# A change to a kernel

A Trainium2 kernel in raw Bass. Each change is traced through the code before it is run; then its result is given, and at the end why.

## The inputs

From the reference program:

~~~python
D_MODEL = 1024
BATCH = 1
SEQ = 512
DEPTH = 2
CHUNK = 64
MIX_WIDTH = D_MODEL
GMLP_WIDTH = MIX_WIDTH // 2
GMLP_GROUPS = 4
GMLP_GROUP_DIM = GMLP_WIDTH // GMLP_GROUPS
GMLP_BLOCK = 128
DIFF_WIDTH = MIX_WIDTH - GMLP_WIDTH
DIFF_HEADS = 4
DIFF_VDIM = DIFF_WIDTH // DIFF_HEADS
DIFF_QK_DIM = DIFF_VDIM // 2
ROPE_THETA = 10000.0
QBLK = 128
FFN_HIDDEN = int(math.ceil(8 * D_MODEL / 3 / 256)) * 256
Q_WIDTH = DIFF_HEADS * 2 * DIFF_QK_DIM
K_WIDTH = DIFF_HEADS * 2 * DIFF_QK_DIM
IN_WIDTH = 2 * GMLP_WIDTH + Q_WIDTH + K_WIDTH + DIFF_WIDTH
NORM_EPS = 1e-6
NEG_INF = -1e30
kernel_name = "hybrid_gmlp_diffattn_sandwich"
_drawn_inputs = setup_inputs
def setup_inputs(seed: int = 0) -> dict:
    key = jax.random.key(seed)
    ks = jax.random.split(key, 24)
    f32 = jnp.float32
    nrm = lambda k, shape, scale: jax.random.normal(k, shape, f32) * scale
    gain = lambda k, shape: 1.0 + 0.05 * jax.random.normal(k, shape, f32)
    return {
        "x": jax.random.normal(ks[0], (BATCH, SEQ, D_MODEL), f32),
        "pre_mix_g": gain(ks[1], (DEPTH, D_MODEL)),
        "w_in": nrm(ks[2], (DEPTH, D_MODEL, IN_WIDTH), D_MODEL ** -0.5),
        "gmlp_ln_g": gain(ks[3], (DEPTH, GMLP_WIDTH)),
        "gmlp_ln_b": nrm(ks[4], (DEPTH, GMLP_WIDTH), 0.02),
        "gmlp_ws": nrm(ks[5], (DEPTH, GMLP_GROUPS, GMLP_BLOCK, GMLP_BLOCK), GMLP_BLOCK ** -0.5),
        "gmlp_b": gain(ks[6], (DEPTH, GMLP_GROUPS, GMLP_BLOCK)),
        "lambda_q1": nrm(ks[7], (DEPTH, DIFF_QK_DIM), 0.1),
        "lambda_k1": nrm(ks[8], (DEPTH, DIFF_QK_DIM), 0.1),
        "lambda_q2": nrm(ks[9], (DEPTH, DIFF_QK_DIM), 0.1),
        "lambda_k2": nrm(ks[10], (DEPTH, DIFF_QK_DIM), 0.1),
        "subln_g": gain(ks[11], (DEPTH, DIFF_VDIM)),
        "w_out": nrm(ks[12], (DEPTH, MIX_WIDTH, D_MODEL), MIX_WIDTH ** -0.5),
        "post_mix_g": gain(ks[13], (DEPTH, D_MODEL)),
        "pre_ffn_g": gain(ks[14], (DEPTH, D_MODEL)),
        "w_gate_up": nrm(ks[15], (DEPTH, D_MODEL, 2 * FFN_HIDDEN), D_MODEL ** -0.5),
        "w_down": nrm(ks[16], (DEPTH, FFN_HIDDEN, D_MODEL), FFN_HIDDEN ** -0.5),
        "post_ffn_g": gain(ks[17], (DEPTH, D_MODEL)),
    }
def setup_inputs(seed=0):
    import zlib
    import numpy as np
    out = dict(_drawn_inputs(seed))
    spreads = {}
    factors = {'gmlp_ln_b': 5.784, 'lambda_q2': 3.848}
    for name, (base, spread) in spreads.items():
        noise = np.random.default_rng([zlib.crc32(name.encode()), seed]).standard_normal(out[name].shape)
        drawn = base * np.exp(spread * noise) if base else spread * noise
        out[name] = __import__('jax').numpy.asarray(drawn.astype(out[name].dtype))
    for name, factor in factors.items():
        out[name] = (out[name] * factor).astype(out[name].dtype)
    return out
~~~

## The kernel

This version passes the check below. Parts that the changes do not touch are left out, as marked.

~~~python
import math
from contextlib import ExitStack
import numpy as np
import concourse.bass as bass
from concourse import mybir
F32 = mybir.dt.float32
F32R = mybir.dt.float32r
BF16 = mybir.dt.bfloat16
ALU = mybir.AluOpType
ACT = mybir.ActivationFunctionType
AX_X = mybir.AxisListType.X
P = 128
EPS = 1e-6
NEG_INF = -1e30
def trunk(nc, x, pre_mix_g, w_in, gmlp_ln_g, gmlp_ln_b, gmlp_ws, gmlp_b, lambda_q1, lambda_k1, lambda_q2,
          lambda_k2, subln_g, w_out, post_mix_g, pre_ffn_g, w_gate_up, w_down, post_ffn_g, rope, out):
    L, D, IN = w_in.shape
    S = x.shape[1]
    FF = w_down.shape[1]
    KT = D // P
    ST = S // P
    G = gmlp_ws.shape[1]
    H = G
    HD = lambda_q1.shape[1]
    CH = 64
    FT = FF // P
    SCALE = HD ** -0.5
    NS = H * ST
    HALF = D // 2
    U0, V0, Q0, K0, A0 = 0, G * P, 2 * G * P, 3 * G * P, 4 * G * P
    assert L == 2 and (S, ST, KT, IN, FT) == (512, 4, 2 * G, 5 * G * P, 22) and 2 * HD == P
    C_VG, C_QK, C_VA, C_QK2, C_U, C_OUT, C_GU = 0, 2, 4, 6, 8, 10, 14
    C_DOWN = C_GU + FT
# ... lines 34 to 39 stand in the diff
    QK_BANKS = [4, 5, 6, 7, 0, 1, 0, 1]
    LN_G, LN_B, SUBLN, NPAR = 0, 4, 8, 9
    LAM_INIT = [0.8 - 0.6 * math.exp(-0.3 * l) for l in range(L)]
    ctx = ExitStack()
    with ctx:
        def sb(name, shape, dt=F32, stack=ctx):
# ... lines 46 to 52 stand in the diff
        w_hi = sb("w_hi", [P, 2, 2, CE], F32R)
        w_lo = sb("w_lo", [P, 2, 2, CE], F32R)
        with ExitStack() as mixers:
            v_gate = sb("v_gate", [P, ST, G * P], stack=mixers)
            v_att = sb("v_att", [P, ST, H * P], stack=mixers)
            swap = sb("swap", [P, 2, S], stack=mixers)
            scratch = sb("scratch", [P, 2, D], stack=mixers)
            attnT = sb("attnT", [P, 2048], stack=mixers)
            k_rot = sb("k_rot", [P, H, S], stack=mixers)
            uT = sb("uT", [P, G, S], stack=mixers)
            o_rows = sb("o_rows", [P, ST, H * P], stack=mixers)
            ws = sb("ws", [P, G, P], stack=mixers)
            trig = sb("trig", [P, 2, S], stack=mixers)
            ya_hi = sb("ya_hi", [P, G, S], F32R, mixers)
            wsT = sb("wsT", [P, G, P], stack=mixers)
            g_bias = sb("g_bias", [P, G, P], stack=mixers)
            add_t = sb("add_t", [P, G, P], stack=mixers)
            q_rot = sb("q_rot", [P, H, S], stack=mixers)
            ya_lo = sb("ya_lo", [P, G, S], F32R, mixers)
# ... lines 72 to 79 stand in the diff
        par = sb("par", [P, L, NPAR + 1])
        neg_lam = sb("neg_lam", [P, L])
# ... lines 82 to 107 left out
        par_rows = o_rows[:, 0, 0:P]
        lam_in = o_rows[:, 1, 0:4 * L * HD].rearrange("p (v l d) -> p v l d", v=4, l=L)
        lam_prod = o_rows[:, 2, 0:2 * L * HD].rearrange("p (v l d) -> p v l d", v=2, l=L)
# ... lines 111 to 122 stand in the diff
        gain0_spread = sem("gain0_spread")
        gpost_landed = sem("gpost_landed")
# ... lines 125 to 136 left out
        w_hi_ready = sem("w_hi_ready")
        w_ready = sem("w_ready")
        w_done = sem("w_done")
# ... lines 140 to 142 left out
        xn_ready = sem("xn_ready")
        xn_turned = sem("xn_turned")
        xg_hi_ready = sem("xg_hi_ready")
        xg_ready = sem("xg_ready")
# ... lines 147 to 155 left out
        x_ready = sem("x_ready")
# ... lines 157 to 195 left out
        gm_ready = sem("gm_ready")
        gm_added = sem("gm_added")
# ... lines 198 to 222 stand in the diff
            return t.rearrange("p (k c) -> p k c", k=KT)
        def wide(t):
# ... lines 225 to 229 left out
        def col_half(r):
            return slice(r * P, (r + 1) * P)
        block = ctx.enter_context(nc.Block())
        def weights_of(l, c, h):
# ... lines 234 to 238 left out
            if c < C_U:
                col, head = QK_TILES[2 * (c - C_QK if c < C_VA else c - C_QK2 + 2) + h]
                return tall, w_in_v[l, :, :, col + head * P:col + (head + 1) * P]
            if c < C_OUT:
                col = U0 + (2 * (c - C_U) + h) * P
                return tall, w_in_v[l, :, :, col:col + P]
            if c < C_GU:
                half, part = divmod(c - C_OUT, 2)
                k = 4 * part + 2 * h
                return wide, w_out_v[l, :, k:k + 2, half * HALF:(half + 1) * HALF]
            if c < C_DOWN:
                col = (c - C_GU) * P + h * FF
                return tall, w_gu_v[l, :, :, col:col + P]
            half, k = divmod(4 * (c - C_DOWN) + 2 * h, FT)
            return wide, w_dn_v[l, :, k:k + 2, half * HALF:(half + 1) * HALF]
        @block.sync
        def _(sp):
            x_view = x[0].rearrange("(r p) d -> r p d", p=P)
# ... lines 257 to 263 stand in the diff
                for h in range(2):
                    load_half(l, c, h)
            def load_gain(dst, src, landed):
                sp.dma_start(dst, src.partition_broadcast(P)).then_inc(landed, 16)
            def load_tables(l):
                sp.dma_start(trig[:, :, :], rope.rearrange("t p s -> p t s")).then_inc(tables_landed, 16)
                sp.dma_start(ws[:, :, :], gmlp_ws[l].rearrange("g t s -> t g s")).then_inc(tables_landed, 16)
                sp.dma_start(g_bias[:, :, :], gmlp_b[l].partition_broadcast(P)).then_inc(tables_landed, 16)
            def load_x(r):
                sp.dma_start(x_rows[:, r, :], x_view[r]).then_inc(x_landed[r], 16)
# ... lines 274 to 287 left out
            for n, v in enumerate((lambda_q1, lambda_q2, lambda_k1, lambda_k2)):
                sp.dma_start(lam_in[:, n, :, :], v.partition_broadcast(P)).then_inc(lam_landed, 16)
            for l in range(L):
# ... lines 291 to 293 left out
                else:
                    load(l, 0)
                    load(l, 1)
                    load(l, 2)
                    sp.wait_ge(w_done, upto(l - 1, LAST, 1))
                    load_tables(l)
                load(l, 3)
                load(l, 4)
# ... lines 302 to 314 stand in the diff
                d = slice(half * HALF, (half + 1) * HALF)
                sp.wait_ge(x_ready, 8 * (2 * L - 1) + n + 1)
                sp.dma_start(out[0, r * P:(r + 1) * P, d], x_rows[:, r, d]).then_inc(out_stored, 16)
            sp.wait_ge(out_stored, 16 * 2 * ST)
        @block.gpsimd
        def _(pool):
            tt = nc.gpsimd.tensor_tensor
# ... lines 322 to 325 left out
            def low(l, c, h):
                hi, lo = high_low(l, c, h)
                pool.wait_ge(w_hi_ready, upto(l, c, h))
                for piece in (slice(0, CE // 2), slice(CE // 2, CE)):
                    last = tt(lo[:, piece], raw_half(l, c, h)[:, piece], hi[:, piece].bitcast(F32), ALU.subtract)
                last.then_inc(w_ready, 1)
            def gated(l, g):
                pool.wait_ge(gm_added, G * l + g + 1)
                pool.wait_ge(u_gelu, G * l + g + 1)
                u = uT[:, g, :].rearrange("p (n t) -> p n t", n=ST)
                tt(u, u, v_gate[:, :, g * P:(g + 1) * P], ALU.mult).then_inc(ya_mul, 1)
# ... lines 337 to 342 stand in the diff
                        low(l, c, h)
                gated(l, 0)
                gated(l, 1)
                low(l, C_OUT + 1, 0)
# ... lines 347 to 349 left out
                gated(l, 3)
# ... lines 351 to 357 stand in the diff
        def _(pe):
            mm, tr = nc.tensor.matmul, nc.tensor.transpose
            def product(o, stat, mov, first, last):
                mm(o, stat[0], mov[0], start=first, stop=False)
                mm(o, stat[1], mov[0], start=False, stop=False)
                return mm(o, stat[0], mov[1], start=False, stop=last)
            def turn_rows(group, r):
                for half in range(2):
                    pe.wait_ge(xn_ready, 8 * group + 2 * r + half + 1)
                    for k in range(4):
                        at = half * HALF + k * P
# ... lines 369 to 375 stand in the diff
                                   (xg_hi[:, k, cols], xg_lo[:, k, cols]), k == 0, k == KT - 1)
                return last
# ... lines 378 to 384 stand in the diff
                return last
            def value_rows(l, c, c0, rows, into, row_ready, row_done, halves=range(2)):
                for h in halves:
                    k0 = 4 * (c - c0) + 2 * h
                    for r in rows:
# ... lines 390 to 394 left out
                        if rows[-1] == ST - 1 and r == ST - 1:
                            last.then_inc(w_done, 1)
# ... lines 397 to 457 left out
            def qk_half(l, n, ks):
# ... lines 459 to 467 left out
                if ks[-1] == KT - 1:
                    last.then_inc(w_done, 1)
            def u_half(l, t, ks):
# ... lines 471 to 476 left out
                if ks[-1] == KT - 1:
                    last.then_inc(w_done, 1)
            def y_left(r):
                cols = col_half(r)
                return lambda k: ((ya_hi[:, k, cols], ya_lo[:, k, cols]) if k < G else
                                  (xg_hi[:, k, cols], xg_lo[:, k, cols]))
            def out_k(l, k):
# ... lines 484 to 488 left out
                for r in (2, 3, 0, 1) if k == 0 else range(ST):
                    if k == 0 and r == 2:
# ... lines 491 to 497 stand in the diff
                        last.then_inc(w_done, 1)
                    elif k == KT - 1:
                        last.then_inc(y_a_done, 1)
# ... lines 501 to 507 stand in the diff
                        last.then_inc(w_done, 1)
                    elif k == KT - 1:
                        last.then_inc(y_b_done, 1)
# ... lines 511 to 521 stand in the diff
                half, k = divmod(4 * (c - C_DOWN) + 2 * h, FT)
                last = wide_part(l, c, h, 4 * half + r, hid_left(r), range(k, k + 2), 0, FT - 1)
                if r == last_row:
                    last.then_inc(w_done, 1)
                elif k + 2 == FT:
                    last.then_inc(y_b_done if half else y_a_done, 1)
# ... lines 528 to 541 left out
            for l in range(L):
                group = 2 * l
                def gate_row_ready(c, r):
                    pe.wait_ge(xg_ready, 8 * group + 2 * r + c - C_VG + 1)
# ... lines 546 to 666 left out
                for k in range(5, KT):
                    out_k(l, k)
                group = 2 * l + 1
                for r in range(2):
# ... lines 671 to 698 stand in the diff
                    down_rows(l, r)
                if l < L - 1:
# ... lines 701 to 706 left out
        def _(act):
            fn = nc.scalar.activation
            act.dma_start(gpre_row, pre_mix_g[0:1, :]).then_inc(gain0_landed, 16)
            def high(l, c, h):
                n = NC * l + c
                act.wait_ge(raw_landed[n % 2][h], 16 * (n // 2 + 1))
                if home[l, c] is None:
                    if c == C_GU:
# ... lines 715 to 722 stand in the diff
                    high(l, c, h)
            def root_of_row(group, r):
                fn(junk[:, :], x_rows[:, r, :], ACT.Square, accum_out=ssq_x[:, r:r + 1]).then_inc(ssq_x_ready, 1)
                act.wait_ge(ssq_x_ready, ST * group + r + 1)
                fn(root_x[:, r:r + 1], ssq_x[:, r:r + 1], ACT.Sqrt, scale=1.0 / D, bias=eps[:, :])\
                    .then_inc(root_x_ready, 1)
            def xg_high(group, r, halves=range(2)):
                for half in halves:
                    act.wait_ge(xn_turned, 8 * group + 2 * r + half + 1)
                    fn(xg_hi[:, 4 * half:4 * half + 4, col_half(r)], b_tr[4 * half + r][:, :, :], ACT.Copy)\
                        .then_inc(xg_hi_ready, 1)
            def square_a(b, l, r):
                if r < ST - 1:
                    act.wait_ge(y_a_done, 3 * b + r + 1)
                else:
                    act.wait_ge(w_done, upto(l, C_OUT + 1, 1) if b % 2 == 0 else upto(l, C_DOWN + 5, 0))
                if r >= 2:
                    act.wait_ge(ssq_a_ready, ST * b + r - 1)
                fn(junk[:, r % 2 * HALF:(r % 2 + 1) * HALF], bank[r][:, :], ACT.Square, accum_out=ssq_a[:, r:r + 1]).then_inc(ssq_a_ready, 1)
            def root_of_branch(b, l, r):
                if r < ST - 1:
                    act.wait_ge(y_b_done, 3 * b + r + 1)
                else:
                    act.wait_ge(w_done, upto(l, C_OUT + 3, 1) if b % 2 == 0 else upto(l, LAST, 1))
                if r == 0:
                    act.wait_ge(ssq_a_ready, ST * (b + 1))
                fn(junk[:, 0:HALF], bank[4 + r][:, :], ACT.Square, accum_out=ssq_b[:, r:r + 1])\
                    .then_inc(ssq_b_ready, 1)
                if r == 0:
                    act.wait_ge(bias_a_ready, b + 1)
# ... lines 753 to 758 stand in the diff
                    if r == 2:
                        xg_high(group, 0)
                    if r == ST - 1:
                        both_high(*second)
# ... lines 763 to 765 left out
                    act.wait_ge(x_ready, 8 * b + 2 * r + 2)
# ... lines 767 to 787 left out
            for l in range(L):
                def gate_gelu(r):
                    if r < ST - 1:
                        act.wait_ge(vg_done, 3 * l + r + 1)
                    else:
                        act.wait_ge(w_done, upto(l, C_VG + 1, 1))
                    if r == 0:
                        act.wait_ge(w_done, upto(l, C_VG, 1))
                    fn(v_gate[:, r, :], bank[r][:, :], ACT.Gelu).then_inc(vg_gelu, 1)
# ... lines 797 to 955 left out
                both_high(l, 13)
# ... lines 957 to 974 stand in the diff
                        for r in range(ST):
# ... lines 976 to 982 left out
        def _(dve):
            tt, ts, stt, copy = (nc.vector.tensor_tensor, nc.vector.tensor_scalar, nc.vector.scalar_tensor_tensor,
# ... lines 985 to 987 left out
            def norm_row(group, r):
# ... lines 989 to 991 left out
                for half in range(2):
                    d = slice(half * HALF, (half + 1) * HALF)
                    if group == 0:
                        dve.wait_ge(gain0_spread, half + 1)
                    stt(xn[:, r % 2, d], x_rows[:, r, d], rs_x[:, r:r + 1],
                        gpre[:, d] if group else bank[3 + 4 * half][:, :], ALU.mult, ALU.mult)\
                        .then_inc(xn_ready, 1)
            def xg_low(group, r):
                for half in range(2):
                    t = slice(4 * half, 4 * half + 4)
                    dve.wait_ge(xg_hi_ready, 8 * group + 2 * r + half + 1)
                    tt(xg_lo[:, t, col_half(r)], b_tr[4 * half + r][:, :, :], xg_hi[:, t, col_half(r)].bitcast(F32),
                       ALU.subtract).then_inc(xg_ready, 1)
            def gain_a(b):
                dve.wait_ge(gpost_landed, 16 * (b + 1))
                for r in range(ST):
                    dve.wait_ge(ssq_a_ready, ST * b + r + 1)
                    tt(bank[r][:, :], bank[r][:, :], gpost[:, 0:HALF], ALU.mult).then_inc(y_a_gained, 1)
                ts(bias_a[:, :], ssq_a[:, :], 1.0 / D, EPS, ALU.mult, ALU.add).then_inc(bias_a_ready, 1)
            def residual(b, r):
                dve.wait_ge(ssq_b_ready, ST * b + r + 1)
                tt(bank[4 + r][:, :], bank[4 + r][:, :], gpost[:, HALF:D], ALU.mult).then_inc(y_b_gained, 1)
                dve.wait_ge(root_y_ready, ST * b + r + 1)
# ... lines 1015 to 1020 stand in the diff
                stt(x_rows[:, r, HALF:D], bank[4 + r][:, :], rs_y[:, r:r + 1], x_rows[:, r, HALF:D], ALU.mult, ALU.add)\
                    .then_inc(x_ready, 1)
# ... lines 1023 to 1045 left out
            tt(lam_prod, lam_in[:, 0:2, :, :], lam_in[:, 2:4, :, :], ALU.mult).then_inc(lam_steps, 1)
            dve.wait_ge(lam_steps, 1)
            nc.vector.tensor_reduce(lam_sum[:, :, :], lam_prod, AX_X, ALU.add).then_inc(lam_ready, 1)
            for l in range(L):
                def rotate(n):
                    col, h = QK_TILES[n]
# ... lines 1052 to 1189 left out
                scale_head(H - 1)
# ... lines 1191 to 1206 stand in the diff
                    gain_a(2 * l + 1)
                    for r in range(ST):
# ... lines 1209 to 1235 left out
~~~

## The check

Each version is built for the chip and then run in the instruction-level simulator with its race detector on. The run must end, and the outputs must be finite and agree with the reference within bounds. A version can fail by a data race, a semaphore race, a deadlock, NaN or inf, wrong values, a read of memory that it has not written, or a refusal by the build. The simulator fills memory that was never written with NaN and refuses most reads of bytes that still belong to an earlier tile. The race detector takes semaphore waits and drains, with what follows from them, as order. Queue order serves between TensorE's matmuls and transposes, except in the row-tile case below; on another engine it does not order a compute instruction's write after an earlier compute instruction's read, whatever the distance. It also counts as data races, when nothing orders them, two engines on one PSUM bank and 32-partition quadrant, reads included; two matmuls from different row tiles of one tiling mode into one bank and quadrant; and two Pool instructions in which different Q7 cores both read or both write the same 16 partitions, the cores being counted from each operand's start partition. A wait on an engine's compute instruction covers its earlier compute instructions. Most reads of SBUF or PSUM bytes last written under another tensor's name are refused, padding included.

## Change 1, to the kernel above

~~~diff
--- before.py
+++ after.py
@@ -34,6 +34,11 @@
     NC = C_DOWN + 2 * FT // 4
     CE = 1024
     LAST = NC - 1
+    F0 = 2
+    B11, T1, B21, T3, T4, T2, B22 = range(7)
+    SLOTS, SE = 8, 512
+    SETS = [(0, 4, 6), (1, 5, 7)]
+    T_BANKS = {T1: 2, T2: 3}
     SC_BANKS = [(2, 3), (4, 5)]
     T_BANK, O_BANK = 6, 7
     QK_TILES = [(K0, 0), (Q0, 0), (K0, 1), (Q0, 1), (K0, 2), (Q0, 2), (K0, 3), (Q0, 3)]
@@ -46,7 +51,11 @@
             return stack.enter_context(nc.sbuf_tensor(name, shape, dt))
         def sem(name):
             return ctx.enter_context(nc.semaphore(name))
-        x_rows = sb("x_rows", [P, ST, D])
+        with ExitStack() as rows:
+            x_rows = sb("x_rows", [P, ST, D], stack=rows)
+            gpost = sb("gpost", [P, D], stack=rows)
+            gpre = sb("gpre", [P, D], stack=rows)
+        s_part = sb("s_part", [P, 6, 4, 256], F32R)
         xg_hi = sb("xg_hi", [P, KT, S], F32R)
         xg_lo = sb("xg_lo", [P, KT, S], F32R)
         raw = sb("raw", [P, 2, 2, CE])
@@ -72,8 +81,7 @@
         hid_hi = sb("hid_hi", [P, FT, S], F32R)
         hid_lo = sb("hid_lo", [P, FT, S], F32R)
         silu_t = sb("silu_t", [P, 4, S])
-        gpost = sb("gpost", [P, D])
-        gpre = sb("gpre", [P, D])
+        m1 = sb("m1", [P, 256])
         junk = sb("junk", [P, D], BF16)
         ident = sb("ident", [P, P])
         ones = sb("ones", [P, P])
@@ -111,12 +119,25 @@
         lam_sum = o_rows[:, 3, 0:2 * L].rearrange("p (v l) -> p v l", v=2)
         lam_exp = o_rows[:, 3, 64:64 + 2 * L].rearrange("p (v l) -> p v l", v=2)
         lam_d = o_rows[:, 3, 128:128 + L]
+        x_kept = attnT.rearrange("p (r h q) -> p r h q", r=2, h=2)
+        s3_full = o_rows
+        c11_u = silu_t[:, 2, :]
+        u_sum = silu_t[:, 3, :]
+        left, right = slice(0, 256), slice(256, 512)
+        A_PARTS = {"A11": (xg_hi[:, 0:4, left], xg_lo[:, 0:4, left]),
+                   "A12": (xg_hi[:, 4:8, left], xg_lo[:, 4:8, left]),
+                   "A22": (xg_hi[:, 4:8, right], xg_lo[:, 4:8, right]),
+                   "S4": (xg_hi[:, 0:4, right], xg_lo[:, 0:4, right]),
+                   "S3": (s_part[:, 0, :, :], s_part[:, 1, :, :]),
+                   "S2": (s_part[:, 2, :, :], s_part[:, 3, :, :]),
+                   "S1": (s_part[:, 4, :, :], s_part[:, 5, :, :])}
         def attn_t(n, k):
             at = AT_AT[n % ST] + k * P
             return attnT[:, at:at + P]
         banks = ctx.enter_context(nc.psum_tensor("banks", [P, 8, 512], F32))
         bank = [banks[:, i, :] for i in range(8)]
         b_tr = [bank[i][:, :].rearrange("p (r q) -> p r q", r=ST) for i in range(8)]
+        x_spill = nc.dram_tensor("x_spill", [S, D], F32)
         x_landed = [sem(f"x_landed{r}") for r in range(ST)]
         raw_landed = [[sem(f"raw_landed{b}{h}") for h in range(2)] for b in range(2)]
         gain0_landed = sem("gain0_landed")
@@ -198,25 +219,83 @@
         ya_mul = sem("ya_mul")
         ya_hi_ready = sem("ya_hi_ready")
         ya_ready = sem("ya_ready")
+        x_spilled = sem("x_spilled")
+        x_back = sem("x_back")
+        x_summed = sem("x_summed")
+        s_added = sem("s_added")
+        s_hi_ready = sem("s_hi_ready")
+        s_ready = sem("s_ready")
+        s_low_ready = sem("s_low_ready")
+        t_added = sem("t_added")
+        t_ready = sem("t_ready")
+        m1_copied = sem("m1_copied")
+        c11_u_ready = sem("c11_u_ready")
+        u_ready = sem("u_ready")
+        c2_ready = sem("c2_ready")
+        c12_ready = sem("c12_ready")
         silu_done = sem("silu_done")
         prod_done = sem("prod_done")
         hid_hi_ready = sem("hid_hi_ready")
         hid_ready = sem("hid_ready")
-        def upto(l, c, h):
-            return 2 * (NC * l + c) + h + 1
-        home, before, taken = {}, {}, [None, None]
+        def blocks(c):
+            return C_GU + F0 <= c < C_DOWN
+        def count(l, c, i, n_blocks):
+            return sum(n_blocks if blocks(m) else 2 for m in range(NC)) * l + \
+                sum(n_blocks if blocks(m) else 2 for m in range(c)) + i + 1
+        def upto(l, c, i):
+            return count(l, c, i, 7)
+        def low_upto(l, c, i):
+            return count(l, c, i, 5)
+        def s_upto(l, j, name):
+            return 8 * l + 2 * ("S3", "S2", "S1", "S4").index(name) + j + 1
+        def s_hi_upto(l, j, name):
+            return 8 * l + 2 * ("S3", "S1", "S2", "S4").index(name) + j + 1
+        def s_full(j, name):
+            return {"S3": s3_full[:, j, :], "S2": bank[6 + j], "S1": bank[2 + j], "S4": x_kept[:, j, 1, :]}[name]
+        LOW_OF = {B11: 0, B21: 1, T3: 2, T4: 3, B22: 4}
+        T_LOW_OF = {T1: 0, T2: 1}
+        NB = FT - F0
+        def t_upto(l, f, n, each):
+            return each * (NB * l + f - F0) + n + 1
+        home, before, ring, taken = {}, {}, {}, [[None] * 2, [None] * 2]
+        turn_of = 0
         for l in range(L):
+            slots = None
             for c in range(NC):
                 if c == C_GU or (l and c == C_VG):
                     home[l, c] = None
+                elif blocks(c):
+                    if slots is None:
+                        slots = [taken[s // 4][s % 4 // 2] for s in range(SLOTS)]
+                        first_slot = 4 * (turn_of % 2)
+                    for i in range(7):
+                        s = (first_slot + 7 * (c - C_GU - F0) + i) % SLOTS
+                        ring[l, c, i] = s, slots[s]
+                        slots[s] = upto(l, c, i)
+                    if c == C_DOWN - 1:
+                        taken = [[max(slots[4 * b + 2 * h:4 * b + 2 * h + 2]) for h in range(2)] for b in range(2)]
+                        turn_of += NB * 7 % SLOTS // 4
                 else:
-                    b = sum(1 for v in home.values() if v is not None) % 2
-                    home[l, c], before[l, c], taken[b] = b, taken[b], (l, c)
+                    b = turn_of % 2
+                    home[l, c], before[l, c] = b, taken[b]
+                    taken[b] = [upto(l, c, h) for h in range(2)]
+                    turn_of += 1
         def high_low(l, c, h):
             if home[l, c] is not None:
                 return w_hi[:, home[l, c], h, :], w_lo[:, home[l, c], h, :]
             f = 2 * h + (FT - 4 if c == C_GU else 0)
             return [t[:, f:f + 2, :].rearrange("p k s -> p (k s)") for t in (hid_hi, hid_lo)]
+        def factor(l, f, i):
+            s, _ = ring[l, C_GU + f, i]
+            return [t.rearrange("p b h (u c) -> p (b h u) c", u=2)[:, s, :] for t in (w_hi, w_lo)]
+        def block_raw(l, f, row, col):
+            return raw_half(l, C_GU + f, col)[:, row * SE:(row + 1) * SE]
+        def t_place(l, f, i):
+            if i == T3:
+                return block_raw(l, f, 0, 1)
+            if i == T4:
+                return block_raw(l, f, 1, 0)
+            return bank[T_BANKS[i]]
         def raw_half(l, c, h):
             return raw[:, (NC * l + c) % 2, h, :]
         def tall(t):
@@ -257,7 +336,8 @@
             def load_half(l, c, h):
                 n = NC * l + c
                 if n >= 2:
-                    sp.wait_ge(w_ready, upto(0, n - 2, h))
+                    m, d = divmod(n - 2, NC)
+                    sp.wait_ge(w_ready, low_upto(m, d, LOW_OF[B22 if h else T4] if blocks(d) else h))
                 view, src = weights_of(l, c, h)
                 sp.dma_start(view(raw_half(l, c, h)), src).then_inc(raw_landed[n % 2][h], 16)
             def load(l, c):
@@ -302,13 +382,20 @@
                 sp.wait_ge(xn_ready, 8 * (2 * l + 1))
                 load_gain(gpost[:, :], post_mix_g[l], gpost_landed)
                 load_gain(gpre[:, :], pre_ffn_g[l], gpre_landed)
-                for c in range(5, 20):
+                for c in range(5, C_GU + F0 + 1):
                     load(l, c)
-                sp.wait_ge(xn_ready, 8 * (2 * l + 2))
+                for r in range(ST):
+                    sp.wait_ge(x_ready, 16 * l + 2 * r + 2)
+                    sp.dma_start(x_spill[r * P:(r + 1) * P, :], x_rows[:, r, :]).then_inc(x_spilled, 16)
+                for c in range(C_GU + F0 + 1, C_DOWN + 2):
+                    load(l, c)
+                sp.wait_ge(w_done, upto(l, C_DOWN - 1, B22))
+                for r in range(ST):
+                    sp.dma_start(x_rows[:, r, :], x_spill[r * P:(r + 1) * P, :]).then_inc(x_back, 16)
                 load_gain(gpost[:, :], post_ffn_g[l], gpost_landed)
                 if l < L - 1:
                     load_gain(gpre[:, :], pre_mix_g[l + 1], gpre_landed)
-                for c in range(20, NC):
+                for c in range(C_DOWN + 2, NC):
                     load(l, c)
             for n in range(2 * ST):
                 r, half = divmod(n, 2)
@@ -337,6 +424,18 @@
             def gated_low(l, g):
                 pool.wait_ge(ya_hi_ready, G * l + g + 1)
                 tt(ya_lo[:, g, :], uT[:, g, :], ya_hi[:, g, :].bitcast(F32), ALU.subtract).then_inc(ya_ready, 1)
+            def factor_low(l, f, i):
+                hi, lo = factor(l, f, i)
+                full = {B11: block_raw(l, f, 0, 0), B21: block_raw(l, f, 1, 0),
+                        B22: block_raw(l, f, 1, 1)}.get(i) if i in (B11, B21, B22) else t_place(l, f, i)
+                pool.wait_ge(w_hi_ready, upto(l, C_GU + f, i))
+                tt(lo, full, hi.bitcast(F32), ALU.subtract).then_inc(w_ready, 1)
+            def s_low(l, j, name):
+                hi, lo = A_PARTS[name]
+                at = slice(j * P, (j + 1) * P)
+                pool.wait_ge(s_hi_ready, s_hi_upto(l, j, name))
+                tt(lo[:, :, at], s_full(j, name).rearrange("p (k q) -> p k q", k=4), hi[:, :, at].bitcast(F32),
+                   ALU.subtract).then_inc(s_low_ready, 1)
             for l in range(L):
                 for c in range(C_OUT + 1):
                     for h in range(2):
@@ -351,7 +450,30 @@
                 gated_low(l, 2)
                 gated_low(l, 3)
                 low(l, C_OUT + 1, 1)
-                for c in range(C_OUT + 2, NC):
+                for c in range(C_OUT + 2, C_GU + 1):
+                    for h in range(2):
+                        low(l, c, h)
+                for r in range(2):
+                    pool.wait_ge(xg_ready, 8 * (2 * l + 1) + 2 * r + 2)
+                    for half in range(2):
+                        t = slice(4 * half, 4 * half + 4)
+                        last = tt(x_kept[:, r, half, :].rearrange("p (k q) -> p k q", k=4),
+                                  xg_hi[:, t, col_half(r)].bitcast(F32), xg_lo[:, t, col_half(r)].bitcast(F32), ALU.add)
+                    last.then_inc(x_summed, 1)
+                for c in range(C_GU + 1, C_GU + F0):
+                    for h in range(2):
+                        low(l, c, h)
+                s_low(l, 0, "S3")
+                s_low(l, 1, "S3")
+                for i in (B11, B21, T3, T4):
+                    factor_low(l, F0, i)
+                s_low(l, 0, "S4")
+                s_low(l, 1, "S4")
+                factor_low(l, F0, B22)
+                for f in range(F0 + 1, FT):
+                    for i in (B11, B21, T3, T4, B22):
+                        factor_low(l, f, i)
+                for c in range(C_DOWN, NC):
                     for h in range(2):
                         low(l, c, h)
         @block.tensor
@@ -369,7 +491,7 @@
                         last = tr(b_tr[4 * half + r][:, k, :], xn[:, r % 2, at:at + P], ident[:, :])
                     last.then_inc(xn_turned, 1)
             def tall_part(l, c, h, o, ks, cols=slice(0, S)):
-                pe.wait_ge(w_ready, upto(l, c, h))
+                pe.wait_ge(w_ready, low_upto(l, c, h))
                 hi, lo = [tall(t) for t in high_low(l, c, h)]
                 for k in ks:
                     last = product(bank[o][:, cols], (hi[:, k, :], lo[:, k, :]),
@@ -378,7 +500,7 @@
             def tall_tile(l, c, h, o):
                 return tall_part(l, c, h, o, range(KT))
             def wide_part(l, c, h, o, left, ks, first, last_k):
-                pe.wait_ge(w_ready, upto(l, c, h))
+                pe.wait_ge(w_ready, low_upto(l, c, h))
                 hi, lo = [wide(t) for t in high_low(l, c, h)]
                 for u, k in enumerate(ks):
                     last = product(bank[o][:, :], left(k), (hi[:, u, :], lo[:, u, :]), k == first, k == last_k)
@@ -491,7 +613,7 @@
                         pe.wait_ge(a_ready, NS * l + 15)
                     if k == 0 and r < 2:
                         pe.wait_ge(u_copied, G * l + 3 + r)
-                    pe.wait_ge(w_ready, upto(l, c, h))
+                    pe.wait_ge(w_ready, low_upto(l, c, h))
                     hi, lo = [wide(t)[:, u, :] for t in high_low(l, c, h)]
                     last = product(bank[r][:, :], y_left(r)(k), (hi, lo), k == 0, k == KT - 1)
                     if u == 1 and r == ST - 1:
@@ -501,7 +623,7 @@
             def out_rows(l, r, between=lambda: None):
                 for k in range(KT):
                     c, h = C_OUT + 2 + k // 4, k % 4 // 2
-                    pe.wait_ge(w_ready, upto(l, c, h))
+                    pe.wait_ge(w_ready, low_upto(l, c, h))
                     hi, lo = [wide(t)[:, k % 2, :] for t in high_low(l, c, h)]
                     last = product(bank[4 + r][:, :], y_left(r)(k), (hi, lo), k == 0, k == KT - 1)
                     if r == ST - 1 and k % 2:
@@ -511,11 +633,36 @@
                     if k == 2:
                         between()
             def gate_up(l, f, j, cols=slice(0, S), last_cols=True):
-                if j == 0 and f >= 4:
-                    pe.wait_ge(hid_ready, FT * l + f - 3)
-                last = tall_part(l, C_GU + f, j, 4 * j + f % 4, range(KT), cols)
+                last = tall_part(l, C_GU + f, j, 4 * j + f, range(KT), cols)
                 if last_cols:
                     last.then_inc(w_done, 1)
+            def block_product(l, f, i, part, o, cols):
+                if i in LOW_OF:
+                    pe.wait_ge(w_ready, low_upto(l, C_GU + f, LOW_OF[i]))
+                else:
+                    pe.wait_ge(t_ready, t_upto(l, f, T_LOW_OF[i], 2))
+                hi, lo = [t.rearrange("p (k c) -> p k c", k=4) for t in factor(l, f, i)]
+                for k in range(4):
+                    last = product(bank[o][:, cols], (hi[:, k, :], lo[:, k, :]),
+                                   (A_PARTS[part][0][:, k, :], A_PARTS[part][1][:, k, :]), k == 0, k == 3)
+                last.then_inc(w_done, 1)
+            def gate_up_blocks(l, f):
+                b0, b1, b2 = SETS[f % 2]
+                pe.wait_ge(hid_ready, FT * l + f - 1)
+                block_product(l, f, B11, "A11", b0, right)
+                if f == F0:
+                    pe.wait_ge(s_ready, 4 * (l + 1))
+                block_product(l, f, T1, "S1", b1, right)
+                pe.wait_ge(m1_copied, t_upto(l, f, 0, 1))
+                block_product(l, f, B21, "A12", b0, left)
+                if f == F0:
+                    pe.wait_ge(s_low_ready, 4 * l + 2)
+                block_product(l, f, T3, "S3", b1, left)
+                block_product(l, f, T4, "A22", b2, right)
+                block_product(l, f, T2, "S2", b0, right)
+                if f == F0:
+                    pe.wait_ge(s_low_ready, 4 * l + 4)
+                block_product(l, f, B22, "S4", b2, left)
             def hid_left(r):
                 return lambda k: (hid_hi[:, k, col_half(r)], hid_lo[:, k, col_half(r)])
             def down_part(l, c, h, r, last_row=ST - 1):
@@ -671,28 +818,28 @@
                     out_rows(l, r)
                 out_rows(l, 2, lambda: turn_rows(group, 0))
                 out_rows(l, 3, lambda: turn_rows(group, 1))
-                left_cols, right_cols = slice(0, S // 2), slice(S // 2, S)
                 pe.wait_ge(xg_ready, 8 * group + 4)
-                gate_up(l, 0, 0, left_cols, False)
+                gate_up(l, 0, 0, left, False)
                 turn_rows(group, 2)
-                gate_up(l, 0, 1, left_cols, False)
-                gate_up(l, 1, 0, left_cols, False)
+                gate_up(l, 0, 1, left, False)
+                gate_up(l, 1, 0, left, False)
                 turn_rows(group, 3)
-                gate_up(l, 1, 1, left_cols, False)
+                gate_up(l, 1, 1, left, False)
                 pe.wait_ge(xg_ready, 8 * group + 8)
-                for f in range(2):
-                    gate_up(l, f, 0, right_cols)
-                    gate_up(l, f, 1, right_cols)
-                for f in range(2, FT):
-                    gate_up(l, f, 0)
-                    gate_up(l, f, 1)
+                for f in range(F0):
+                    gate_up(l, f, 0, right)
+                    gate_up(l, f, 1, right)
+                for f in range(F0, FT):
+                    gate_up_blocks(l, f)
                 for c in range(C_DOWN, LAST - 1):
                     for h in range(2):
                         half, k = divmod(4 * (c - C_DOWN) + 2 * h, FT)
                         rows = (2, 3, 0, 1) if k == 0 and half == 0 else (0, 1, 2, 3)
                         for r in rows:
-                            if c == C_DOWN and h == 0:
-                                pe.wait_ge(hid_ready, FT * l + FT - 3 + (r + 2) % 4)
+                            if c == C_DOWN and h == 0 and r < 2:
+                                pe.wait_ge(c11_u_ready, t_upto(l, FT - 2 + r, 0, 1))
+                            elif c == C_DOWN + 5 and half and k == 0:
+                                pe.wait_ge(hid_ready, FT * (l + 1))
                             down_part(l, c, h, r, rows[-1])
                 group = 2 * l + 2
                 for r in range(2):
@@ -715,8 +862,8 @@
                         act.wait_ge(sc_ready, NS * (l + 1))
                     else:
                         act.wait_ge(w_done, upto(l - 1, C_DOWN + 6, 0))
-                elif before[l, c] is not None:
-                    act.wait_ge(w_done, upto(*before[l, c], h))
+                elif before[l, c][h] is not None:
+                    act.wait_ge(w_done, before[l, c][h])
                 fn(high_low(l, c, h)[0], raw_half(l, c, h), ACT.Copy).then_inc(w_hi_ready, 1)
             def both_high(l, c):
                 for h in range(2):
@@ -753,6 +900,20 @@
                 act.wait_ge(ssq_b_ready, ST * b + r + 1)
                 fn(root_y[:, r:r + 1], ssq_b[:, r:r + 1], ACT.Sqrt, scale=1.0 / D, bias=bias_a[:, r:r + 1])\
                     .then_inc(root_y_ready, 1)
+            def s_high(l, j, name):
+                act.wait_ge(s_added, s_upto(l, j, "S4" if name == "S2" else name))
+                fn(A_PARTS[name][0][:, :, j * P:(j + 1) * P], s_full(j, name).rearrange("p (k q) -> p k q", k=4),
+                   ACT.Copy).then_inc(s_hi_ready, 1)
+            def factor_high(l, f, i):
+                n = NC * l + C_GU + f
+                if i in (B11, B21, B22):
+                    act.wait_ge(raw_landed[n % 2][i == B22], 16 * (n // 2 + 1))
+                    full = block_raw(l, f, int(i != B11), int(i == B22))
+                else:
+                    act.wait_ge(t_added, t_upto(l, f, {T1: 0, T3: 1, T2: 3, T4: 3}[i], 4))
+                    full = t_place(l, f, i)
+                act.wait_ge(w_done, ring[l, C_GU + f, i][1])
+                fn(factor(l, f, i)[0], full, ACT.Copy).then_inc(w_hi_ready, 1)
             def boundary(b, l, first, second):
                 group = b + 1
                 for r in range(ST):
@@ -957,18 +1118,62 @@
                 for r in range(ST):
                     square_a(2 * l, l, r)
                 boundary(2 * l, l, (l, C_GU), (l, C_GU + 1))
-                def hidden(f):
-                    o = f % 4
+                def silu(f):
                     act.wait_ge(w_done, upto(l, C_GU + f, 0))
-                    fn(silu_t[:, o, :], bank[o][:, :], ACT.Silu).then_inc(silu_done, 1)
+                    fn(silu_t[:, f % 2, :], bank[f][:, :], ACT.Silu).then_inc(silu_done, 1)
+                def copy_m1(f):
+                    act.wait_ge(w_done, upto(l, C_GU + f, B11))
+                    fn(m1[:, :], bank[SETS[f % 2][0]][:, right], ACT.Copy).then_inc(m1_copied, 1)
+                def silu_11(f):
+                    act.wait_ge(c11_u_ready, t_upto(l, f, 0, 1))
+                    fn(silu_t[:, f % 2, left], c11_u[:, left], ACT.Silu)
+                def silu_21(f):
+                    act.wait_ge(c2_ready, t_upto(l, f, 0, 1))
+                    fn(silu_t[:, f % 2, right], bank[SETS[f % 2][2]][:, right], ACT.Silu).then_inc(silu_done, 1)
+                def hidden_high(f):
                     act.wait_ge(prod_done, FT * l + f + 1)
-                    fn(hid_hi[:, f, :], bank[4 + o][:, :], ACT.Copy).then_inc(hid_hi_ready, 1)
-                both_high(l, C_GU + 2)
-                hidden(0)
-                hidden(1)
-                for f in range(2, FT):
-                    both_high(l, C_GU + 1 + f)
-                    hidden(f)
+                    fn(hid_hi[:, f, :], bank[SETS[f % 2][1]][:, :], ACT.Copy).then_inc(hid_hi_ready, 1)
+                act.wait_ge(x_spilled, 16 * ST * (l + 1))
+                for name in ("S3", "S1", "S2"):
+                    for j in range(2):
+                        s_high(l, j, name)
+                factor_high(l, F0, B11)
+                silu(0)
+                factor_high(l, F0, T1)
+                factor_high(l, F0, B21)
+                hidden_high(0)
+                silu(1)
+                factor_high(l, F0, T3)
+                factor_high(l, F0, T4)
+                factor_high(l, F0, T2)
+                hidden_high(1)
+                act.wait_ge(w_done, upto(l, C_GU + F0 - 1, 1))
+                s_high(l, 0, "S4")
+                s_high(l, 1, "S4")
+                factor_high(l, F0, B22)
+                for f in range(F0, FT):
+                    later = f + 1 < FT
+                    if later:
+                        factor_high(l, f + 1, B11)
+                    else:
+                        both_high(l, C_DOWN)
+                    if f > F0:
+                        silu_11(f - 1)
+                        silu_21(f - 1)
+                    copy_m1(f)
+                    if later:
+                        factor_high(l, f + 1, T1)
+                    if f > F0:
+                        hidden_high(f - 1)
+                    if later:
+                        factor_high(l, f + 1, B21)
+                        factor_high(l, f + 1, T3)
+                        factor_high(l, f + 1, T4)
+                        factor_high(l, f + 1, T2)
+                        factor_high(l, f + 1, B22)
+                silu_11(FT - 1)
+                silu_21(FT - 1)
+                hidden_high(FT - 1)
                 for c in range(C_DOWN + 1, NC):
                     both_high(l, c)
                     if c == C_DOWN + 6:
@@ -1015,6 +1220,8 @@
                 nc.vector.reciprocal(rs_y[:, r:r + 1], root_y[:, r:r + 1]).then_inc(rs_y_ready, 1)
                 dve.wait_ge(rs_y_ready, ST * b + r + 1)
                 dve.wait_ge(y_a_gained, ST * b + r + 1)
+                if b % 2 and r == 0:
+                    dve.wait_ge(x_back, 16 * ST * (b // 2 + 1))
                 stt(x_rows[:, r, 0:HALF], bank[r][:, :], rs_y[:, r:r + 1], x_rows[:, r, 0:HALF], ALU.mult, ALU.add)\
                     .then_inc(x_ready, 1)
                 dve.wait_ge(y_b_gained, ST * b + r + 1)
@@ -1191,16 +1398,122 @@
                 for h in range(H):
                     head_low(h)
                 boundary(2 * l)
+                def s_sum(j, name):
+                    a11, a12 = x_kept[:, j, 0, :], x_kept[:, j, 1, :]
+                    a21, a22 = bank[2 + j][:, :], bank[6 + j][:, :]
+                    s2 = s_full(j, "S2")
+                    if name == "S3":
+                        one, other, op = a11, a21, ALU.subtract
+                    elif name == "S2":
+                        dve.wait_ge(s_added, s_upto(l, j, "S3"))
+                        one, other, op = a22, s_full(j, "S3"), ALU.subtract
+                    else:
+                        dve.wait_ge(s_added, s_upto(l, j, "S2"))
+                        one, other, op = (s2, a11, ALU.add) if name == "S1" else (a12, s2, ALU.subtract)
+                    tt(s_full(j, name), one, other, op).then_inc(s_added, 1)
+                def s_low(j, name):
+                    hi, lo = A_PARTS[name]
+                    at = slice(j * P, (j + 1) * P)
+                    dve.wait_ge(s_hi_ready, s_hi_upto(l, j, name))
+                    tt(lo[:, :, at], s_full(j, name).rearrange("p (k q) -> p k q", k=4), hi[:, :, at].bitcast(F32),
+                       ALU.subtract).then_inc(s_ready, 1)
+                def t_sum(f, i):
+                    b12, b22 = block_raw(l, f, 0, 1), block_raw(l, f, 1, 1)
+                    if i == T1:
+                        n = NC * l + C_GU + f
+                        for h in range(2):
+                            dve.wait_ge(raw_landed[n % 2][h], 16 * (n // 2 + 1))
+                        if f == F0:
+                            dve.wait_ge(s_ready, 4 * (l + 1))
+                        else:
+                            dve.wait_ge(t_ready, t_upto(l, f - 1, 0, 2))
+                        tt(t_place(l, f, T1), b12, block_raw(l, f, 0, 0), ALU.subtract).then_inc(t_added, 1)
+                    elif i == T3:
+                        dve.wait_ge(t_added, t_upto(l, f, 0, 4))
+                        tt(t_place(l, f, T3), b22, b12, ALU.subtract).then_inc(t_added, 1)
+                    elif i == T2:
+                        if f > F0:
+                            dve.wait_ge(t_ready, t_upto(l, f - 1, 1, 2))
+                        tt(t_place(l, f, T2), b22, t_place(l, f, T1), ALU.subtract).then_inc(t_added, 1)
+                    else:
+                        dve.wait_ge(t_added, t_upto(l, f, 2, 4))
+                        dve.wait_ge(w_ready, low_upto(l, C_GU + f, LOW_OF[B21]))
+                        tt(t_place(l, f, T4), block_raw(l, f, 1, 0), t_place(l, f, T2), ALU.subtract)\
+                            .then_inc(t_added, 1)
+                def t_low(f, i):
+                    hi, lo = factor(l, f, i)
+                    dve.wait_ge(w_hi_ready, upto(l, C_GU + f, i))
+                    tt(lo, t_place(l, f, i), hi.bitcast(F32), ALU.subtract).then_inc(t_ready, 1)
+                def sums_of_u(f):
+                    b0, b1, _ = SETS[f % 2]
+                    dve.wait_ge(m1_copied, t_upto(l, f, 0, 1))
+                    dve.wait_ge(w_done, upto(l, C_GU + f, T2))
+                    if f > F0:
+                        dve.wait_ge(silu_done, FT * l + f)
+                        dve.wait_ge(c2_ready, t_upto(l, f - 1, 0, 1))
+                    tt(c11_u.rearrange("p (a q) -> p a q", a=2), bank[b0].rearrange("p (a q) -> p a q", a=2),
+                       m1[:, :].unsqueeze(1).to_broadcast([P, 2, 256]), ALU.add).then_inc(c11_u_ready, 1)
+                    dve.wait_ge(c11_u_ready, t_upto(l, f, 0, 1))
+                    tt(u_sum.rearrange("p (a q) -> p a q", a=2), bank[b1].rearrange("p (a q) -> p a q", a=2),
+                       c11_u[:, right].unsqueeze(1).to_broadcast([P, 2, 256]), ALU.add).then_inc(u_ready, 1)
+                def outer_blocks(f):
+                    _, b1, b2 = SETS[f % 2]
+                    dve.wait_ge(u_ready, t_upto(l, f, 0, 1))
+                    dve.wait_ge(w_done, upto(l, C_GU + f, B22))
+                    tt(bank[b1][:, left], bank[b2][:, left], u_sum[:, right], ALU.add).then_inc(c12_ready, 1)
+                    o = banks[:, b1:b2 + 1:b2 - b1, right]
+                    tt(o, o, u_sum[:, left].unsqueeze(1).to_broadcast([P, 2, 256]), ALU.add).then_inc(c2_ready, 1)
                 def hidden(f):
-                    o = f % 4
+                    up = bank[SETS[f % 2][1]]
+                    if f < F0:
+                        dve.wait_ge(w_done, upto(l, C_GU + f, 1))
+                    else:
+                        dve.wait_ge(c12_ready, t_upto(l, f, 0, 1))
+                        dve.wait_ge(c2_ready, t_upto(l, f, 0, 1))
                     dve.wait_ge(silu_done, FT * l + f + 1)
-                    dve.wait_ge(w_done, upto(l, C_GU + f, 1))
-                    tt(bank[4 + o][:, :], bank[4 + o][:, :], silu_t[:, o, :], ALU.mult).then_inc(prod_done, 1)
+                    tt(up[:, :], up[:, :], silu_t[:, f % 2, :], ALU.mult).then_inc(prod_done, 1)
+                def hidden_low(f):
                     dve.wait_ge(hid_hi_ready, FT * l + f + 1)
-                    tt(hid_lo[:, f, :], bank[4 + o][:, :], hid_hi[:, f, :].bitcast(F32), ALU.subtract)\
+                    tt(hid_lo[:, f, :], bank[SETS[f % 2][1]][:, :], hid_hi[:, f, :].bitcast(F32), ALU.subtract)\
                         .then_inc(hid_ready, 1)
-                for f in range(FT):
-                    hidden(f)
+                dve.wait_ge(x_summed, 2 * (l + 1))
+                for name in ("S3", "S2", "S1", "S4"):
+                    for j in range(2):
+                        s_sum(j, name)
+                for name in ("S1", "S2"):
+                    for j in range(2):
+                        s_low(j, name)
+                t_sum(F0, T1)
+                t_sum(F0, T3)
+                hidden(0)
+                hidden_low(0)
+                t_low(F0, T1)
+                t_sum(F0, T2)
+                t_sum(F0, T4)
+                t_low(F0, T2)
+                hidden(1)
+                hidden_low(1)
+                for f in range(F0, FT):
+                    later = f + 1 < FT
+                    if f > F0:
+                        outer_blocks(f - 1)
+                    if later:
+                        t_sum(f + 1, T1)
+                    if f > F0:
+                        hidden(f - 1)
+                    if later:
+                        t_sum(f + 1, T3)
+                    if f > F0:
+                        hidden_low(f - 1)
+                    if later:
+                        t_low(f + 1, T1)
+                        t_sum(f + 1, T2)
+                        t_sum(f + 1, T4)
+                        t_low(f + 1, T2)
+                    sums_of_u(f)
+                outer_blocks(FT - 1)
+                hidden(FT - 1)
+                hidden_low(FT - 1)
                 if l < L - 1:
                     boundary(2 * l + 1)
                 else:
~~~

### Trace

1. Hunks in diff order.
- Constants: `F0 = 2`, block indices B11 0, T1 1, B21 2, T3 3, T4 4, T2 5, B22 6, `SLOTS` 8, PSUM sets (0,4,6)/(1,5,7), T1 in bank 2, T2 in bank 3.
- SBUF: `s_part` (24 KiB) takes the bytes of `x_rows`, `gpost`, `gpre` (16+4+4 KiB); `m1` adds 1 KiB.
- Views: `x_kept` on attnT, `s3_full` on o_rows, `c11_u` and `u_sum` on silu_t[2], [3]. DRAM: `x_spill`.
- New semaphores; `upto` counts 7 per block chunk, `low_upto` 5; slot ring for w_hi/w_lo.
- SP: raw reload waits, spill and restore of x_rows.
- Pool: `factor_low`, `s_low`, `x_summed`.
- PE: `block_product`, `gate_up_blocks`, new down-row waits.
- ACT: `s_high`, `factor_high`, the new FFN loop with `both_high(l, C_DOWN)` inside it.
- DVE: `s_sum`, `t_sum`, `t_low`, the U sums, and an `x_back` wait.

2. Is the algebra right? The S sums are S3=A11-A21, S2=A22-S3, S1=S2+A11, S4=A12-S2. The T sums are T1=B12-B11, T3=B22-B12, T2=B22-T1, and T4=B21-T2, which is negated. `c11_u` holds M2+M1 on the left and M6+M1 on the right. `u_sum` adds M7 and M5 to M1+M6. `outer_blocks` then adds M3, M4 and M5. The negated T4 fits the plus sign on M4, so the four output blocks are the right ones.

3. Does `s_part` overwrite live rows? ACT has `act.wait_ge(x_spilled, 16 * ST * (l + 1))` before its first S write. Each `s_high` also waits on `s_added`, which comes after DVE's earlier reads of gpost and gpre. The low halves wait on `s_hi_ready`. Restoring waits on `w_done` of (C_DOWN-1, B22), after the last PE read of s_part, and the first odd-branch residual waits on `x_back`. The restore rewrites every x_rows byte under its own name, so this aliasing holds.

4. PSUM sharing at the start: rows 2 and 3 lie in banks 2, 6, 3, 7, while `gate_up` for f=0,1 uses 0, 4, 1, 5. S1 replaces banks 2/3 and S2 banks 6/7. T1 goes into bank 2 only after `s_ready` 4(l+1), and PE waits for that same count before T1(F0), hence before its first write of bank 6. ACT reads S2 only after S4 was added, so DVE and ACT do not meet in bank 6 or 7.

5. Does T1(f+1) overwrite bank 2 while T2(f) still reads it? The `t_ready` wait alone covers only t_low(f,T1), which precedes that read. The T4 sum of f waits `t_upto(l, f, 2, 4)`, the completion of T2's sum, and stands earlier in the same stream. That line supplies the order. T4 overwrites B21 only after `low_upto(..., LOW_OF[B21])`.

6. Raw reload: half 0 waits for T4's low and half 1 for B22's low. Pool's order B11, B21, T3, T4, B22 equals `LOW_OF` 0..4, and DVE's sums on those bytes precede T4's high. The counts agree. Elided PE bodies are not judged.

7. The ring in the steady state. Use number n is 7(f-2)+i, in slot (first_slot+n)%8. Use n waits for use n-8. For f+1=3: B11 (n=7) takes its slot's earlier value; T1 (n=8) waits for (2,B11), B21 (n=9) for (2,T1), and T3 (n=10) for (2,B21). In ACT's iteration f=2 the order is factor_high(3,B11), copy_m1(2), factor_high(3,T1), factor_high(3,B21), factor_high(3,T3). PE holds B21(2) behind `pe.wait_ge(m1_copied, t_upto(l, f, 0, 1))`, and copy_m1(2) stands before every ACT wait that needs B21(2). No cycle there.

8. A middle trip, f=10: factor_high(11,B11), n=63, waits for n=55, which is (9,B22). PE reaches it after B21(9), whose m1 copy was in iteration 9. PE's B11(10) wants hid_ready for hidden 0..8, and `hidden_high(8)` was issued in iteration 9. DVE's hidden_low(9) follows ACT's hidden_high(9), which needs only PE B11(10). The trip advances.

9. The last trip, f=21. `later` is false, so ACT does `both_high(l, C_DOWN)` first, then silu_11(20), silu_21(20) and copy_m1(21). What does `high(l, C_DOWN, h)` wait for? Uses run n=0..139 (20 chunks of 7). `turn_of += NB * 7 % SLOTS // 4` adds 140%8//4 = 1, so C_DOWN takes the buffer opposite to first_slot's. Relative to first_slot its slots are 4, 5, 6, 7, last used by n=132, 133, 134, 135. Chunk f=21 begins at n=133, so these are (20,B22), (21,B11), (21,T1), (21,B21).

10. `taken` takes the maximum of each pair: half 0 gets `upto(l, C_GU+21, B11)` and half 1 gets `upto(l, C_GU+21, B21)`. Either parity of first_slot gives this, because the swap is symmetric. `high` uses it through `act.wait_ge(w_done, before[l, c][h])`; home of C_DOWN is not None.

11. Can half 0 pass? It needs PE B11(21), which needs hid_ready of hidden 0..19; hidden_high(19) was issued in iteration 20. It passes. Half 1 needs w_done from B21(21). PE runs B11(21), then T1(21), then waits `m1_copied` for t_upto(0,21,0,1) = 0+19+0+1 = 20. ACT has issued copy_m1 for f=2..20, which is 19 increments. The twentieth is copy_m1(21), behind the blocked `high(l, C_DOWN, 1)` on the same ACT stream.

12. Could anything else break it? `m1_copied` is incremented only in `copy_m1`. T1(21) cannot bring w_done to B21's count: w_done stops one short. DVE later waits on silu_done(20), which ACT gives only after `both_high`, and Pool waits for C_DOWN half 1's high. SP waits for B22's w_done before restoring. Each waits on the same cycle.

13. Are there failures before that point? c11_u is rewritten only after `silu_done` FT*l+f, and silu_t[f%2] after `prod_done` of f-2. x_kept covers hid_hi f=14..17 and s3_full hid_lo f=4,5, both read long before those hid tiles are written, and C_GU's factors sit in f=18..21. The added VectorE operations have at most one PSUM input (`s_sum` S2 reads bank 6+j and o_rows), and Pool touches only SBUF.

14. Ranking: the ACT/PE cycle at f=21 of layer 0 holds on every schedule, since it depends only on stream order and counts. No earlier race was found in the printed lines. The forecast is a deadlock, ACT waiting for w_done of (21,B21) and PE waiting for m1_copied 20.

Verdict before the run: it deadlocks (chance of passing: 3 in 100).

### Result

The version deadlocked.

~~~text
DeadlockException: Deadlock detected!
simulate(): machine quiescent with 27 timeline(s) still parked — deadlock:
  core 0 I-12322: parked on SemWait { wait: SyncWait { sync_type: semaphore, id: 201, ant_name: Some("silu_done"), wait_mode: sem_ge_imm, wait_value: Some(21), wait_reg: None }, receive_overhead_ns: 7 }
  core 0 I-229: parked on SemWait { wait: SyncWait { sync_type: semaphore, id: 125, ant_name: Some("w_done"), wait_mode: sem_ge_imm, wait_value: Some(172), wait_reg: None }, receive_overhead_ns: 0 }
  core 0 I-4449: parked on SemWait { wait: SyncWait { sync_type: semaphore, id: 196, ant_name: Some("m1_copied"), wait_mode: sem_ge_imm, wait_value: Some(20), wait_reg: None }, receive_overhead_ns: 12 }
[cut]
~~~

## Trying a fix

Steps 9 to 11 found it. `m1_copied` 20 is PE before B21(21); `silu_done` 21 matches DVE's `sums_of_u(21)`; `w_done` 172 is 32+133+7, SP's B22 wait. ACT's line, expected at 168, is cut. `copy_m1(21)` must precede `both_high(l, C_DOWN)`.

~~~diff
--- before.py
+++ after.py
@@ -839,5 +839,5 @@
                             if c == C_DOWN and h == 0 and r < 2:
                                 pe.wait_ge(c11_u_ready, t_upto(l, FT - 2 + r, 0, 1))
-                            elif c == C_DOWN + 5 and half and k == 0:
+                            elif c == C_DOWN + 5 and h == 0:
                                 pe.wait_ge(hid_ready, FT * (l + 1))
                             down_part(l, c, h, r, rows[-1])
@@ -1156,6 +1156,4 @@
                     if later:
                         factor_high(l, f + 1, B11)
-                    else:
-                        both_high(l, C_DOWN)
                     if f > F0:
                         silu_11(f - 1)
@@ -1164,4 +1162,6 @@
                     if later:
                         factor_high(l, f + 1, T1)
+                    else:
+                        both_high(l, C_DOWN)
                     if f > F0:
                         hidden_high(f - 1)
~~~

The twentieth m1 copy now frees B21(21), then `high` for C_DOWN. A hidden race is mended too: C_DOWN+5, half 0, reads `hid_lo` 20 and 21 before its `hid_ready` wait; `w_ready` orders `hidden_high(21)` there, but not `hidden_low(21)`. The earlier wait also covers half 1 and closes no cycle, since DVE needs only B22(21) and ACT work already issued. Counts are unchanged; left-out lines and layer 1 remain risks. Chance of passing: 84 in 100.

The patched version passed the check.

The run confirms that the reordered ACT stream ends. It does not show the `hid_ready` hunk to be needed, since no run tested it alone; the patched version was not run on a chip. One correction: `silu_done` 21 is the wait of `hidden(20)`, which stands before `sums_of_u(21)` in DVE's stream. The patch cures the cycle. It gives up issuing half 0 of C_DOWN early; moving only half 1, or moving both behind the loop, would also do.

## Why change 1 failed

An engine's stream does not pass an unmet wait. The code gives the counts, and the Trainium skill's "Debugging Trainium Hangs" page lists unsatisfiable semaphore waits as a cause of hangs. A chip would hang too.

Before the change, C_DOWN's buffer was last used by chunk f=20, and PE needed no later ACT work to finish it. The waits of the first down part's four rows also rose to the full `hid_ready` count, which the last row waited for, before any later tile was read.

The trace in hindsight. The forecast of a deadlock was right. Steps 9 to 11 decided it, and step 12 foresaw that DVE and SP would park behind it.

One later fault was not named. Step 1 lists the new down-row waits, but no step checks them: PE reads `hid_lo[:, 21, :]` in half 0 at k=20, and the only wait for the full `hid_ready` count stood after that read. By the printed lines nothing orders DVE's last `hidden_low` before it. The deadlock kept the failing version from reaching that read, and the patched version moved the wait in the same try, so no run showed this race.

To carry over. When operands move into a shared slot ring, compute at the hand-over to the next phase which use each new tenant waits for, and check that nothing which that use needs, directly or through another engine, stands later in the waiting engine's own stream.
